# A change to a kernel

A Trainium2 kernel in raw Bass. Each change is traced through the code before it is run; then its result is given, and at the end why.

## The inputs

From the reference program:

~~~python
D_MODEL = 1024
BATCH = 1
SEQ = 512
DEPTH = 2
GRID_W = 64
D_MIX = D_MODEL
ATTN_WIDTH = D_MIX // 2
SSD_WIDTH = D_MIX - ATTN_WIDTH
HEAD_DIM = 64
N_Q_HEADS = ATTN_WIDTH // HEAD_DIM
N_KV_HEADS = 2
KV_WIDTH = N_KV_HEADS * HEAD_DIM
Q_BLOCK = 128
ROPE_THETA = 10000.0
ROPE_AXIS_DIM = HEAD_DIM // 2
SSD_HEAD_DIM = 64
SSD_HEADS = SSD_WIDTH // SSD_HEAD_DIM
SSD_GROUPS = 2
D_STATE = 128
D_CONV = 5
CONV_PAD = D_CONV // 2
CHUNK = 128
CONV_CH = SSD_WIDTH + 2 * SSD_GROUPS * D_STATE
DT_MIN = 0.001
DT_MAX = 0.1
D_IN_PROJ = ATTN_WIDTH + 2 * KV_WIDTH + SSD_WIDTH + CONV_CH + 2 * SSD_HEADS
D_FF = -(-8 * D_MODEL // (3 * 256)) * 256
EPS = 1e-6
DEPTH_2 = 1
HG_HEADS = 8
HG_HEAD_DIM = 128
HG_WIDTH = HG_HEADS * HG_HEAD_DIM
HG_CHUNK = 64
LRU_WIDTH = D_MODEL
LRU_HEADS = 8
LRU_HEAD_DIM = LRU_WIDTH // LRU_HEADS
LRU_CONV = 4
LRU_C = 8.0
CONV_WIDTH = D_MODEL
CONV_KERNEL = 31
N_BRANCH = 3
D_FF_2 = 2816
_first_inputs = second_inputs
_narrow_inputs = second_inputs
def setup_inputs(seed=0):
    out = dict(first_inputs(seed))
    for name, value in second_inputs(seed + 1).items():
        if name != "x":
            out[name + "_2"] = value
    return out
def setup_inputs(seed=0):
    import zlib
    import numpy as np
    out = dict(_drawn_inputs(seed))
    spreads = {}
    factors = {'q_norm_w': 8.0,
     'k_norm_w': 8.0,
     'cv_dw_b_2': 3.15,
     'cv_ln_g_2': 5.155,
     'cv_ln_b_2': 5.108}
    for name, (base, spread) in spreads.items():
        noise = np.random.default_rng([zlib.crc32(name.encode()), seed]).standard_normal(out[name].shape)
        drawn = base * np.exp(spread * noise) if base else spread * noise
        out[name] = __import__('jax').numpy.asarray(drawn.astype(out[name].dtype))
    for name, factor in factors.items():
        out[name] = (out[name] * factor).astype(out[name].dtype)
    return out
~~~

## The kernel

This version passes the check below. Parts that the changes do not touch are left out, as marked.

~~~python
import numpy as np
import concourse.bass as bass
from concourse import mybir
F32 = mybir.dt.float32
F32R = mybir.dt.float32r
U8 = mybir.dt.uint8
ALU = mybir.AluOpType
ACT = mybir.ActivationFunctionType
AX = mybir.AxisListType.X
P = 128
T = 512
D = 1024
DT = 8
FT = 22
NH = 8
CH = 4
# ... lines 17 to 23 left out
TAPS = 31
# ... lines 25 to 29 left out
WIDE = 400
# ... lines 31 to 114 left out
    return at, n
# ... lines 116 to 134 stand in the diff
    "silu": (("act", 0.6),), "fhi": (("act", 0.62),), "zsilu": (("act", 0.95),), "conv0": (("act", 0.69),),
# ... lines 136 to 144 left out
    "low": (("dve", 1.23),), "ulo": (("dve", 0.75),), "scale": (("dve", 0.75),), "hlo": (("dve", 0.7),), "acc": (("dve", 0.7),),
    "gs": (("dve", 0.7),), "mul": (("dve", 0.7),), "flo": (("dve", 0.7),), "add": (("dve", 1.5),), "xscale": (("dve", 0.75),),
    "conv": (("dve", 3.2),), "dt": (("act", 0.5), ("dve", 0.9)), "rcs": (("dve", 1.5),), "rope": (("dve", 1.4),), "xtd": (("dve", 0.7),),
# ... lines 148 to 154 stand in the diff
    "ylo": (("dve", 0.7),), "tap": (("dve", 0.75),), "xbt": (("dve", 2.5),), "ldecay": (("act", 0.7),), "lclip": (("dve", 1.1),),
    "llog": (("act", 1.4),), "ldiff": (("dve", 0.7),), "lmult": (("act", 0.65),), "lscan": (("dve", 1.95),), "yl": (("dve", 0.7),), "merge": (("dve", 1.1),),
    "hrow": (("pe", 0.36),), "hadd": (("dve", 0.9),), "hsq": (("act", 0.45),), "hsum": (("pe", 0.5),),
# ... lines 158 to 163 stand in the diff
    **dict.fromkeys("root hroot hsq rroot dta ex dexp gsq exp small rln dd eb roroot ldecay llog lmult croot".split(), LOG_EXP),
    **dict.fromkeys("silu zsilu xsilu cvsilu qsilu gsilu".split(), "silu"),
# ... lines 166 to 169 left out
PR_OF = [i % 3 if i < 8 else (3, 4, 2, 0, 1)[(i - 8) % 5] for i in range(4 * NH)]
# ... lines 171 to 173 left out
class Order:
# ... lines 175 to 180 left out
        self.bank, self.after = {}, {}
        self.emptied, self.bank_end, self.held = {b: [] for b in range(8)}, [0.0] * 8, set()
        self.ring = {"main": (0, 1, 2, 3), "side": (4, 5, 6, 7)}
        self.next_load = self.next_split = self.next_slot = 0
        self.used = 0
        self.slot_of, self.final, self.low, self.rhs, self.token = {}, {}, {}, {}, {}
# ... lines 187 to 189 left out
        self.chains, self.filler, self.pace = [], [], 0.1
    def add(self, *step):
        group = GROUP.get(step[0], step[0])
        self.count[group] = self.n[step] = self.count.get(group, 0) + 1
        self.steps.append(step)
        t = self.now
        if FUNCTIONS.get(step[0], self.functions) != self.functions:
            self.functions = FUNCTIONS[step[0]]
            self.engine_end["act"] += 1.28
        for engine, us in TIMES.get(step[0], ()):
            t = self.engine_end[engine] = max(t, self.engine_end[engine]) + us
            if engine == "pe":
                self.now = t
            t += HANDOVER
        self.end[step] = t
        return step
    def take(self, key, ring="main"):
# ... lines 207 to 209 left out
        self.bank[key], self.after[key] = b, self.emptied[b]
    def free(self, key, *evictions):
        b = self.bank[key]
        self.held.discard(b)
        self.emptied[b] = list(evictions)
        self.bank_end[b] = max(self.end[step] for _, step in evictions)
# ... lines 216 to 226 left out
        self.low[k] = self.add("low", k)
# ... lines 228 to 239 left out
    def spawn(self, chain):
        self.chains.append([self.now, chain])
# ... lines 242 to 266 left out
    def run(self, ready=None):
        while self.chains and not (ready and ready()):
            chain = min(self.chains, key=lambda c: c[0])
            if chain[0] > self.now:
                self.fill(chain[0])
                self.now = max(self.now, chain[0])
            self.resume(chain)
    def until(self, *steps):
        while any(self.end.get(s, self.now + 1) > self.now for s in steps):
            yield 0.1
# ... lines 277 to 322 left out
    def chunk(self, p, c):
        if c == CH - 1:
            self.release()
# ... lines 326 to 331 stand in the diff
            self.take((*p, c))
        for b in range(CH // 2):
            self.take((*p, "rest", b), "side")
# ... lines 335 to 365 left out
    def sum_ahead(self):
# ... lines 367 to 369 left out
        self.take(("sum", 8, 1), "side")
        self.add("sumx", 8)
    def mean_square(self, m):
# ... lines 373 to 379 stand in the diff
        yield self.add("sum", m)
# ... lines 381 to 453 left out
    def rotated(self, l, t):
# ... lines 455 to 461 left out
        if t > 0:
            yield from self.until(("rope", l, t - 1))
        root = self.add("rroot", l, t)
        self.free(("rmm", l, t), ("act_rooted", root))
# ... lines 466 to 478 stand in the diff
# ... lines 479 to 503 left out
    def pair_chunk(self, l, u):
# ... lines 505 to 514 left out
        self.take(("pv", l, u), "side")
        yield self.add("pv", l, u)
        self.free(("pv", l, u), ("dve_yv", self.add("yv", l, u)))
# ... lines 518 to 524 stand in the diff
                yield from self.until(("exp", l, 2 * u - 3))
# ... lines 526 to 541 left out
    def to_tokens(self, l):
# ... lines 543 to 546 left out
        for i in range(2):
            self.take(("xT", l, i), "side")
            last = self.add("xT", l, i)
# ... lines 550 to 590 left out
    def ssd_decay(self, l):
        yield from self.until(("rope", l, 4))
        self.add("limits", l)
        for d in range(2):
            for g in range(2):
                yield from self.room()
                self.take(("run", l, d, g), "side")
                run = self.add("run", l, d, g)
# ... lines 599 to 640 left out
    def ssd_gate(self, l, c, offs):
# ... lines 642 to 647 left out
        ytc = self.add("ytc", l, c)
# ... lines 649 to 672 left out
    def block1(self, l):
        self.add("tables", l)
        self.spill(l)
# ... lines 676 to 700 stand in the diff
        for c in IN_ORDER:
            if c < 10:
                raw(2 + t, c * P)
                self.spawn(self.rotated(l, t))
                t += 1
            else:
# ... lines 707 to 713 stand in the diff
        self.run(lambda: ("yv", l, NH // 2 * CH - 1) in self.n and ("yb", l, CH - 1) in self.n)
# ... lines 715 to 719 left out
        self.ring.update(main=(0, 1, 2, 3), side=(4, 5, 6, 7))
# ... lines 721 to 725 left out
    def recurrences(self, *pair):
# ... lines 727 to 731 left out
        for k in range(len(LEVELS) + 1):
# ... lines 733 to 739 left out
            for i in pair:
                last = self.add("lp", i, k)
# ... lines 742 to 745 left out
    def crossed(self, j):
# ... lines 747 to 777 left out
        yield ry
# ... lines 779 to 785 stand in the diff
            self.free(("lp", j, k), ("act_half", self.add("half", j)))
# ... lines 787 to 835 left out
    def lru(self, j):
# ... lines 837 to 840 left out
        if j > 0:
# ... lines 842 to 848 stand in the diff
            self.take(("gates", j, i), "side")
# ... lines 850 to 864 left out
    def center(self):
# ... lines 866 to 885 left out
        self.free(("cmm",), ("act_rooted", root))
        yield root
# ... lines 888 to 894 stand in the diff
            yield from self.added(("cacc", j - 2))
        yield self.add("cen", j)
        yield self.add("csq", j)
        if j > 0:
            if j > 1:
# ... lines 900 to 906 stand in the diff
        yield self.add("cvsilu", j)
# ... lines 908 to 912 left out
    def branch(self, x, j):
        self.product(("bg", x, j), ("H", 6), "w_in_mix_2", 0, 8192 + x * D + j * P)
        self.free(("bg", x, j), ("act_bsig", self.add("bsig", x, j)))
        if x == 0 and j == 0:
            self.run(lambda: ("ylo", 7) in self.n)
# ... lines 918 to 924 stand in the diff
# ... lines 925 to 933 left out
        self.ring.update(main=(0, 1, 2, 3, 4, 5), side=(6, 7))
# ... lines 935 to 939 left out
        self.ring.update(main=(0, 1, 2, 3), side=(4, 5, 6, 7))
# ... lines 941 to 1024 left out
def build(nc, xkeep, stream, xin, vecs, consts, masks, limits, rope, hbias, gates, out):
# ... lines 1026 to 1030 left out
    def sb(name, kib, shape, dt=F32):
        return nc.alloc_sbuf_tensor_at(name, [P] + shape, dt, offset=base + int(kib * K))
# ... lines 1033 to 1052 left out
    ACC = sb("ACC", 204, [T])
    SQF, SQ, HF = two_by_two("SQF", 74)
# ... lines 1055 to 1061 left out
    RQ = sb("RQ", 0, [4, T])
    ROT = sb("ROT", 148, [2, T])
    COS = sb("COS", 152, [T])
# ... lines 1065 to 1072 stand in the diff
    NM = sb("NM", 206, [8])
    RSM = sb("RSM", 206.0625, [8])
    RIN = sb("RIN", 206.125, [8])
    DTR = sb("DTR", 206.25, [CH, 16])
    SGB = sb("SGB", 74, [4, T])
# ... lines 1078 to 1101 left out
    QB, KB = (QKF[:, i * T:(i + 2) * T].rearrange("p (a b) -> p a b", a=2) for i in (0, 2))
    GB = sb("GB", 12, [2, T])
    YL = sb("YL", 0, [DT, T])
# ... lines 1105 to 1110 left out
    SGA = sb("SGA", 152, [2, T])
# ... lines 1112 to 1115 left out
    CU = sb("CU", 164, [DT, T])
    VH = sb("VH", 180, [CH, D])
    MG = sb("MG", 180, [DT, T])
# ... lines 1119 to 1129 left out
    PS = [nc.alloc_psum_tensor(f"PS{i}", [P, 512], F32) for i in range(8)]
# ... lines 1131 to 1133 left out
    S = {name: nc.alloc_semaphore(name) for name in SIGNALS}
    s_head, s_con, s_rope, s_hb, s_out, s_spill, s_lim, s_keys = (nc.alloc_semaphore(x) for x in ("s_head", "s_con", "s_rope", "s_hb", "s_out", "s_spill", "s_lim", "s_keys"))
# ... lines 1136 to 1140 left out
    PRS = (PR[:, 0, :], PR[:, 1, :], SGB[:, 1, :], RQ[:, 3, :], RQ[:, 0, :])
# ... lines 1142 to 1167 left out
    def first_and_last(j, h):
# ... lines 1169 to 1174 stand in the diff
        return x.rearrange("p (h d) -> p h d", h=8)
# ... lines 1176 to 1180 left out
        def wait_ge(self, sem, value):
            if self.passed.get(id(sem), 0) < value:
                self.passed[id(sem)] = value
                self.engine.wait_ge(sem, value)
# ... lines 1185 to 1206 left out
    def tensor_engine(e):
# ... lines 1208 to 1217 left out
        for step in o.steps:
# ... lines 1219 to 1274 left out
            elif kind == "zrow":
# ... lines 1276 to 1278 left out
                out, rest = PS[o.bank[*p, c]][:, 0:WIDE], PS[o.bank[*p, "rest", c // 2]]
                rest = rest[:, 256 * (c % 2):256 * (c % 2) + 256]
# ... lines 1281 to 1418 left out
            elif kind == "yb":
                l, c = a
                q.wait_ge(S["act_ytc"], n["ytc", l, c])
                transposes(step, [YTS[c % 2][:, i * P:(i + 1) * P] for i in range(4)]).then_inc(S["pe_yb"], 1)
            elif kind == "zT":
                l, i = a
                q.wait_ge(S["dve_zout"], n["zout", l, CH - 1])
                transposes(step, [Z[:, c, i * P:(i + 1) * P] for c in range(CH)]).then_inc(S["pe_turn"], 1)
            elif kind == "qk":
# ... lines 1428 to 1443 stand in the diff
                m = u // CH
                emptied(q, step)
                q.wait_ge(S["act_v"], n["v", l])
                q.wait_ge(S["act_pt"], n["pta", l, 2 * u + 1])
# ... lines 1448 to 1452 left out
            elif kind == "lp":
                j, k = a
                emptied(q, step)
                left, right = KB[:, j % 2, :], QB[:, j % 2, :]
# ... lines 1457 to 1522 left out
    def scalar_engine(e):
# ... lines 1524 to 1535 left out
        for step in o.steps:
# ... lines 1537 to 1554 left out
            elif kind == "sq":
# ... lines 1556 to 1565 left out
                if m == 5:
                    e.activation(HF[:, 1, :] if j == 0 else SQ[:, 1, :], X[:, j, :], ACT.Square, scale=VEC[:, NORM_COLUMN[4] + j:NORM_COLUMN[4] + j + 1])
                    dst = ACC[:, :] if j == 0 else SQ[:, 0, :]
                else:
                    dst = ACC[:, :] if j == 0 else SQ[:, j % 2, :]
# ... lines 1571 to 1600 left out
            elif kind == "hhi":
                m, j = a
                q.wait_ge(S["dve_scale"], n["scale", m, j])
                q.wait_ge(S["pe_slot"], o.slot_of[o.after[step]] + 1)
                e.copy(HHI[:, j, :], HF[:, j % 2, :]).then_inc(S["act_xhigh"], 1)
            elif kind == "silu":
                f, j = a
                q.wait_ge(S["dve_gs"], n["gs", f, j])
                e.activation(SQ[:, j % 2, :], SQ[:, j % 2, :], ACT.Silu).then_inc(S["act_silu"], 1)
            elif kind == "fhi":
                f, j = a
                q.wait_ge(S["dve_mul"], n["mul", f, j])
# ... lines 1613 to 1620 stand in the diff
                e.activation(Z[:, c, 0:WIDE], PS[o.bank["z", l, c]][:, 0:WIDE], ACT.Silu, scale=RSC[:, c:c + 1])
                e.activation(Z[:, c, WIDE:T], rest, ACT.Silu, scale=RSC[:, c:c + 1]).then_inc(S["act_zsilu"], 1)
            elif kind == "dt":
                l, = a
                done(q, ("z", l))
                for b in range(CH // 2):
                    rest = PS[o.bank["z", l, "rest", b]][:, :].rearrange("p (c t) -> p c t", c=2)
                    t = e.copy(DTR[:, 2 * b:2 * b + 2, :], rest[:, :, 240:256])
                t.then_inc(S["act_dt"], 1)
            elif kind == "conv0":
                l, j = a
                done(q, ("xbc", l, j))
                e.activation(XBC[:, j, :], PS[o.bank["xbc", l, j]][:, :], ACT.Copy, scale=col(l, "cw", 16 + j)).then_inc(S["act_conv0"], 1)
            elif kind == "xsilu":
                l, j = a
                q.wait_ge(S["dve_conv"], n["conv", l, j])
# ... lines 1637 to 1645 stand in the diff
                done(q, ("z", l))
                q.wait_ge(S["act_rooted"], n["root", 2 * l])
# ... lines 1648 to 1650 left out
                t.then_inc(S["act_v"], 1)
            elif kind == "rsq":
                l, t = a
                q.wait_ge(S["act_raw"], n["raw", l, 2 + t])
# ... lines 1655 to 1657 left out
                e.activation(SGB[:, 0, :], RQ[:, (2 + t) % 4, :], ACT.Square).then_inc(S["act_square"], 1)
            elif kind == "rroot":
                l, t = a
                if t > 0:
# ... lines 1662 to 1667 stand in the diff
                q.wait_ge(S["pe_turn"], n["xT", l, b])
                if b == 1:
                    e.copy(XST[:, 1:4, 0:P], got[:, 0:3 * P].rearrange("p (c t) -> p c t", t=P))
                    e.copy(XST[:, 1, P:2 * P], got[:, 3 * P:4 * P]).then_inc(S["act_xta"], 1)
                elif b == 2:
                    e.copy(XST[:, 2:4, P:2 * P], got[:, 0:2 * P].rearrange("p (c t) -> p c t", t=P))
                    e.copy(XST[:, 1, 2 * P:4 * P], got[:, 2 * P:4 * P]).then_inc(S["act_xta"], 1)
                else:
                    e.copy(XST[:, 2:4, 2 * P:4 * P], got[:, :].rearrange("p (c t) -> p c t", t=2 * P)).then_inc(S["act_xta"], 1)
# ... lines 1677 to 1714 left out
            elif kind == "yz":
                l, i = a
                q.wait_ge(S["pe_turn"], n["zT", l, i])
                e.activation(YHI[:, 4 + i, :], PS[o.bank["zT", l, i]][:, :], ACT.Copy, scale=col(l, "sn", i)).then_inc(S["act_yz"], 1)
            elif kind == "exp":
                l, i = a
                k = i % 8
                q.wait_ge(S["dve_max"], n["max", l, i])
# ... lines 1723 to 1736 stand in the diff
                q.wait_ge(S["pe_turn"], n["pT", l, i])
                if u >= 2:
                    q.wait_ge(S["pe_pv"], n["pv", l, u - 2])
                e.copy(PT[:, u % 2, i % 2, :, :].rearrange("p k q -> p (k q)"), PS[o.bank["pT", l, i]][:, :]).then_inc(S["act_pt"], 1)
            elif kind == "yv":
# ... lines 1742 to 1744 left out
                e.copy(YHI[:, u // CH, at_], PS[o.bank["pv", l, u]][:, 0:P]).then_inc(S["act_yv"], 1)
# ... lines 1746 to 1827 left out
            elif kind == "cv0":
# ... lines 1829 to 1832 left out
                e.activation(CVA[:, j % 2, :], CU[:, j, :], ACT.Identity, bias=vec("cvb", j),
                             scale=vec("cvw", 8 * (TAPS - 1) + j)).then_inc(S["act_cv0"], 1)
# ... lines 1835 to 1878 left out
            elif kind == "bsig":
                x, j = a
                done(q, ("bg", x, j))
                if x < 2:
                    dst = SGA[:, j % 2, :]
# ... lines 1884 to 1920 left out
    def vector_engine(e):
# ... lines 1922 to 1929 left out
        for step in o.steps:
# ... lines 1931 to 2039 left out
            elif kind == "conv":
                l, j = a
                q.wait_ge(S["act_conv0"], n["conv0", l, j])
                acc, src = XBC[:, j, :], PS[o.bank["xbc", l, j]]
# ... lines 2044 to 2058 left out
            elif kind == "rcs":
                l, t = a
                q.wait_ge(s_rope, 32 * (l + 1))
                q.wait_ge(S["act_raw"], n["raw", l, 2 + t])
                q.wait_ge(s_turn[t % 2], 64 * ((3 - t % 2) * l + t // 2 + 1))
                if t > 0:
                    q.wait_ge(S["dve_rope"], n["rope", l, t - 1])
                w = QNS if t else col(l, "kn", 0, 2)
                e.scalar_tensor_tensor(SGB[:, 2, :], RQ[:, (2 + t) % 4, :], w[:, 0:1], COS[:, :], ALU.mult, ALU.mult)
# ... lines 2068 to 2078 stand in the diff
                e.tensor_copy(XST[:, 0, :], PS[o.bank["xT", l, b]][:, :]).then_inc(S["dve_xtd"], 1)
# ... lines 2080 to 2166 left out
                e.tensor_tensor(by_head(YB[:, :]), by_head(PS[o.bank["off", l, c, d]][:, :]),
                                heads_by(EX[:, 2 + d, c, 8 * d:8 * d + 8]), ALU.mult).then_inc(S["dve_goff"], 1)
# ... lines 2169 to 2174 left out
                settle(e.tensor_tensor(YA[:, :], YA[:, :], PS[o.bank["yb", l, c]][:, :], ALU.add))
# ... lines 2176 to 2196 left out
                e.tensor_reduce(NM[:, k:k + 1], PS[o.bank["qk", l, i]][:, :], AX, ALU.max, negate=True).then_inc(S["dve_max"], 1)
# ... lines 2198 to 2259 left out
            elif kind == "up":
                j, k = a
                qk, kk = QB[:, j % 2, :], KB[:, j % 2, :]
# ... lines 2263 to 2265 left out
                    e.tensor_tensor(qk, qk, totals(j, 1), ALU.mult).then_inc(S["dve_up"], 1)
# ... lines 2267 to 2273 left out
                    e.tensor_tensor(x, x, over, ALU.mult).then_inc(S["dve_up"], 1)
# ... lines 2275 to 2278 left out
                    e.tensor_scalar(kk[:, 0:P], kk[:, 0:P], total[:, 1:2], None, ALU.mult).then_inc(S["dve_up"], 1)
# ... lines 2280 to 2350 left out
            elif kind == "yls":
                x, j = a
                src = (YL, CU, MG)[x - 1][:, j, :]
# ... lines 2354 to 2380 left out
    def gpsimd_engine(e):
        q = Waits(e)
        for step in o.steps:
# ... lines 2384 to 2400 left out
            elif kind == "ya":
# ... lines 2402 to 2408 left out
                    q.wait_ge(S["dve_zout"], n["zout", l, c - 2])
# ... lines 2410 to 2415 stand in the diff
                    done(q, ("hf", j))
                    e.memset(SAD[:, j, :, :], 0.0)
                    e.memset(SAC[:, j, :, :], 0.0).then_inc(S["pool_sac"], 1)
    def sync_engine(e):
        q = Waits(e)
        e.dma_start(VEC[:, 0:DT], vecs[:, 0:DT]).then_inc(s_head, 16)
        for step in o.steps:
# ... lines 2423 to 2429 left out
            elif kind == "load":
# ... lines 2431 to 2434 left out
                src = stream[offset[k]:offset[k] + P * size].rearrange("(p n) -> p n", p=P)
                e.dma_start(WR[:, k % RAW, 0:size], src).then_inc(s_w[k % RAW], 16)
            elif kind == "tables":
# ... lines 2438 to 2441 left out
                e.dma_start(SIN[:, :], rope[:, T:2 * T]).then_inc(s_rope, 16)
            elif kind == "swap":
                l, t = a
                q.wait_ge(S["act_raw"], n["raw", l, 2 + t])
                if t > 1:
                    q.wait_ge(S["dve_rope"], n["rope", l, t - 2])
                for i in range(0, P, 64):
                    e.dma_start(ROT[i:i + 32, t % 2, :], RQ[i + 32:i + 64, (2 + t) % 4, :]).then_inc(s_turn[t % 2], 16)
# ... lines 2450 to 2459 stand in the diff
                e.dma_start(MSF[:, :, :], masks).then_inc(s_hb, 16)
            elif kind == "gwload":
                j, = a
                if j < 2:
                    q.wait_ge(S["dve_up"], n["up", 6, LAST])
# ... lines 2465 to 2479 left out
def shape_constants():
# ... lines 2481 to 2492 left out
    half = 16
# ... lines 2494 to 2500 left out
    rope = np.concatenate([np.cos(ang), sign * np.sin(ang)], 1).astype(np.float32)
    return consts.astype(np.float32), masks, limits, rope
def kernel(**inputs):
# ... lines 2504 to 2547 left out
# ... lines 2548 to 2554 stand in the diff
# ... lines 2555 to 2562 left out
~~~

## The check

Each version is built for the chip and then run in the instruction-level simulator with its race detector on. The run must end, and the outputs must be finite and agree with the reference within bounds. A version can fail by a data race, a semaphore race, a deadlock, NaN or inf, wrong values, a read of memory that it has not written, or a refusal by the build. The simulator fills memory that was never written with NaN and refuses most reads of bytes that still belong to an earlier tile. The race detector takes semaphore waits and drains, with what follows from them, as order. Queue order serves between TensorE's matmuls and transposes, except in the row-tile case below; on another engine it does not order a compute instruction's write after an earlier compute instruction's read, whatever the distance. It also counts as data races, when nothing orders them, two engines on one PSUM bank and 32-partition quadrant, reads included; two matmuls from different row tiles of one tiling mode into one bank and quadrant; and two Pool instructions in which different Q7 cores both read or both write the same 16 partitions, the cores being counted from each operand's start partition. A wait on an engine's compute instruction covers its earlier compute instructions. Most reads of SBUF or PSUM bytes last written under another tensor's name are refused, padding included.

## Change 1, to the kernel above

~~~diff
--- before.py
+++ after.py
@@ -116,19 +116,19 @@
 SIGNALS = (
     "act_bsig act_bt act_ca act_cbsig act_chain act_conv0 act_cv0 act_cvout act_cvsilu act_dexp act_half act_spread "
     "act_ex act_exp act_fk act_ga act_gact act_gelu act_gln act_gm act_gsilu act_gsq act_high act_lx "
-    "act_mu act_prs act_own act_pt act_qsilu act_raw act_root5 act_rooted act_silu act_sof act_square act_tanh act_v act_xb0 "
+    "act_mu pool_prs act_own act_pt act_qsilu act_raw act_root5 act_rooted act_silu act_sof act_square act_tanh act_v act_xb0 "
     "act_xhigh act_uhi act_xsilu act_xta act_yv act_yz act_zsilu dve_acc dve_add dve_cen dve_chain dve_conv dve_cscale "
     "dve_cu dve_da dve_dt dve_gd dve_gi dve_goff dve_gs dve_gt dve_gyb dve_hv dve_low dve_mask "
     "dve_macc dve_cacc dve_max dve_merge dve_mul dve_nrm dve_own dve_pick dve_runb pe_run dve_rf dve_rf0 "
     "dve_rcs dve_root5 dve_rope dve_ry dve_scale dve_stadd dve_tap dve_ulo dve_w dve_w45 dve_xbt dve_xc dve_xd dve_xlow dve_xscale "
     "dve_xtd pool_ya dve_yl dve_yv dve_yz dve_zout pe_cums pe_dec pe_gates pe_lp pe_off pe_ones pe_pv pe_qk "
-    "pe_ro pe_sc pe_half pe_slot pe_st pe_token pe_turn pe_yb pe_yt act_ytc pool_sac pe_far pe_near dve_up dve_tots dve_warm act_dt "
+    "pe_ro pe_sc pe_half pe_slot pe_st pe_token pe_turn pe_yb pe_yt act_ytc pool_sac pe_far pe_near dve_up dve_tots dve_warm act_dt act_qhigh dve_qlow "
 ).split()
 TIMES = {
     "row": (("pe", 0.68),), "zrow": (("pe", 0.9),), "trow": (("pe", 1.36),), "sum": (("pe", 0.9),), "sumx": (("pe", 0.86),),
     "rmm": (("pe", 0.86),), "swap": (("sp", 1.8),), "kdup": (("sp", 3.0),), "xT": (("pe", 0.45),), "bT": (("pe", 0.45),),
     "zT": (("pe", 0.45),), "cums": (("pe", 0.6),), "st": (("pe", 0.87),), "sc": (("pe", 0.45),),
-    "run": (("pe", 0.9),), "runa": (("dve", 0.75),), "runb": (("dve", 0.75),), "dec": (("pe", 1.0),), "off": (("pe", 0.87),), "yt": (("pe", 1.75),), "ytc": (("act", 0.6),), "yb": (("pe", 0.45),), "qk": (("pe", 1.2),), "pT": (("pe", 0.45),),
+    "run": (("pe", 0.9),), "runa": (("dve", 0.75),), "runb": (("dve", 0.75),), "dec": (("pe", 1.0),), "off": (("pe", 0.87),), "yt": (("pe", 1.75),), "ytc": (("act", 0.6),), "yb": (("pe", 0.45),), "qk": (("pe", 0.92),), "qhi": (("act", 1.15),), "qlo": (("dve", 1.3),), "pT": (("pe", 0.45),),
     "pv": (("pe", 0.95),), "lp": (("pe", 0.65),), "near": (("pe", 0.45),), "far": (("pe", 0.9),), "ro": (("pe", 2.1),), "romm": (("pe", 0.86),),
     "gates": (("pe", 1.72),), "mean": (("pe", 0.86),), "cmm": (("pe", 0.86),), "macc": (("dve", 0.7),), "cacc": (("dve", 0.7),),
     "high": (("act", 1.04),), "uhi": (("act", 0.71),), "hhi": (("act", 0.62),), "sq": (("act", 0.61),), "root": (("act", 1.4),),
@@ -148,7 +148,7 @@
     "dta": (("dve", 0.3), ("act", 0.5), ("dve", 0.2), ("act", 0.3), ("dve", 1.0)), "dte": (("dve", 0.4),),
     "xd": (("dve", 0.7),), "stadd": (("dve", 1.0),), "mask": (("dve", 0.7),), "xc": (("dve", 1.4),),
     "w": (("dve", 0.7),), "ya": (("pool", 1.1),), "goff": (("dve", 1.5),), "gyb": (("dve", 1.5),), "zout": (("dve", 0.7),),
-    "yz": (("act", 0.65), ("dve", 0.75)), "max": (("dve", 0.7),), "nrm": (("dve", 0.2),), "prs": (("act", 0.66),),
+    "yz": (("act", 0.65), ("dve", 0.75)), "max": (("dve", 0.7),), "nrm": (("dve", 0.2),), "prs": (("pool", 1.1),),
     "yv": (("act", 0.35), ("dve", 0.35)), "hv": (("dve", 0.75),),
     "cu": (("dve", 0.7),), "rf": (("dve", 1.1),), "tots": (("dve", 1.8),), "up": (("dve", 0.75),),
     "pick": (("dve", 0.45),), "spread": (("act", 0.8),), "half": (("act", 0.8),), "ry": (("dve", 1.6),),
@@ -158,6 +158,9 @@
     "hroot": (("act", 1.0),), "hscale": (("dve", 0.42),),
     "yls": (("dve", 0.7),), "cen": (("dve", 0.7),), "cscale": (("dve", 0.7),),
 }
+DELAY = {"v": 1.0, "zsilu": 2.0, "pace1": 4.0, "pace2": 6.0, "turned": 1.2, "ss": 1.6, "hsum": 1.6, "picked": 0.3, "lru": 3.0,
+         "sq": 0.6, "third": 0.8, "merged": 0.7, "until": 0.1}
+MAIN_BANKS = (5, 6, 7)
 HANDOVER = 0.2
 LOG_EXP = "natural_log_exp_and_others"
 FUNCTIONS = {
@@ -326,6 +329,15 @@
         else:
             self.tokens += 1
             self.token[p, c] = self.tokens
+    def tokens_taken(self, l):
+        z, dt = ("z", l), self.add("dt", l)
+        yield DELAY["v"]
+        v = self.add("v", l)
+        for c in (2, 3, 0, 1):
+            yield DELAY["zsilu"]
+            self.free((*z, c), ("act_zsilu", self.add("zsilu", l, c)))
+            if c % 2:
+                self.free((*z, "rest", c // 2), ("act_zsilu", ("zsilu", l, c)), ("act_v", v), ("act_dt", dt))
     def product_wide(self, p, rhs, name, i, c0, rescaled):
         self.rhs[p] = rhs
         for c in range(CH):
@@ -373,7 +385,7 @@
         yield from self.until(("acc", m, DT - 1))
         count = 2 if m in (*TOKEN_NORM, 5) else 1
         if m == 5:
-            yield 1.6
+            yield DELAY["ss"]
         yield from self.room(count)
         for t in range(count):
             self.take(("sum", m, t), "side")
@@ -466,13 +478,15 @@
         yield root
         yield from self.until(("rcs", l, t))
         yield self.add("rope", l, t)
+        yield self.add("qhi", l, t)
+        yield self.add("qlo", l, t)
         if t == 0:
             yield self.add("kdup", l)
     def turned(self, l, t):
         if t > 1:
             yield from self.added(("rope", l, t - 2))
         yield self.add("swap", l, t)
-        yield 1.2
+        yield DELAY["turned"]
         if t > 0:
             yield from self.added(("rope", l, t - 1))
         self.add("rcs", l, t)
@@ -518,7 +532,7 @@
     def attention(self, l):
         yield from self.until(("v", l))
         for u in range(NH // 2 * CH):
-            yield from self.until(("kdup", l), ("rope", l, 1 + u // 4))
+            yield from self.until(("kdup", l), ("qlo", l, 1 + u // 4))
             if u >= 1:
                 yield from self.added(("qk", l, u - 1))
             if u >= 2:
@@ -676,25 +690,20 @@
         self.advance(SPL)
         if l == 1:
             self.add("w45")
-        self.pace = 4.0
+        self.pace = DELAY["pace1"]
         self.spawn(self.mean_square(2 * l))
         z = ("z", l)
         self.product_wide(z, ("U", 2 * l), "w_in", l, 640, RESCALED[l])
         self.add("qns", l)
-        dt = self.add("dt", l)
-        for c in range(CH):
-            self.free((*z, c), ("act_zsilu", self.add("zsilu", l, c)))
-        v = self.add("v", l)
-        for b in range(CH // 2):
-            self.free((*z, "rest", b), ("act_zsilu", ("zsilu", l, 2 * b + 1)), ("act_v", v), ("act_dt", dt))
+        self.spawn(self.tokens_taken(l))
         def raw(t, c0):
             self.product(("raw", l, t), ("H", 2 * l), "w_in", l, c0)
             taken(t)
         def taken(t):
             if t == 6:
-                self.run(lambda: ("kdup", l) in self.n)
+                self.run(lambda: ("qlo", l, 0) in self.n)
             self.free(("raw", l, t), ("act_raw", self.add("raw", l, t)))
-        self.ring.update(main=(4, 5, 6), side=(0, 1, 2, 3, 7))
+        self.ring.update(main=MAIN_BANKS, side=tuple(b for b in range(8) if b not in MAIN_BANKS))
         for chain in (self.to_tokens, self.ssd_states, self.attention):
             self.spawn(chain(l))
         t = 0
@@ -707,7 +716,7 @@
                 self.product(("xbc", l, c - 10), ("H", 2 * l), "w_in", l, c * P)
                 self.spawn(self.conv(l, c - 10))
         self.ring.update(main=tuple(range(8)), side=tuple(range(8)))
-        self.pace = 6.0
+        self.pace = DELAY["pace2"]
         self.run(lambda: ("xsilu", l, 7) in self.n)
         for chain in (self.ssd_decay, self.ssd_scores, self.ssd_rows):
             self.spawn(chain(l))
@@ -779,7 +788,7 @@
         yield self.add("yhi", j)
         self.add("ylo", j)
     def picked(self, j, k):
-        yield 0.3
+        yield DELAY["picked"]
         if k == len(LEVELS):
             if j >= 2:
                 yield from self.added(("ro", j - 2))
@@ -842,7 +851,7 @@
             yield from self.added(("xbt", j - 1))
         yield self.add("xb0", j)
         yield self.add("xbt", j)
-        yield 3.0
+        yield DELAY["lru"]
         yield from self.added(("gwload", j))
         yield from self.room(2)
         for i in range(2):
@@ -888,7 +897,7 @@
         for j in range(8):
             self.spawn(self.third(j))
     def squared(self, j):
-        yield 0.6 * j
+        yield DELAY["sq"] * j
         if j >= 1:
             yield from self.added(("cen", j - 1))
         if j >= 3:
@@ -900,7 +909,7 @@
                 yield from self.added(("cacc", j - 1))
             self.add("cacc", j)
     def third(self, j):
-        yield 0.8 * j
+        yield DELAY["third"] * j
         yield self.add("cscale", j)
         if j > 0:
             yield from self.added(("cvsilu", j - 1))
@@ -918,7 +927,7 @@
         self.product(("br", x, j), ("split", x) if x else ("heads",), "w_branch_2", x, j * P)
         self.spawn(self.merged(x, j))
     def merged(self, x, j):
-        yield 0.7
+        yield DELAY["merged"]
         if j > 0:
             yield from self.added(("merge", x, j - 1))
         self.free(("br", x, j), ("dve_merge", self.add("merge", x, j)))
@@ -1065,8 +1074,8 @@
     SIN = sb("SIN", 154, [T])
     Z = sb("Z", 156, [CH, T])
     XBC = sb("XBC", 164, [DT, T])
-    Q = sb("Q", 180, [4, T])
-    KD = sb("KD", 188, [2, T])
+    QS = (sb("QS", 180, [4, T], F32R), sb("QS2", 207.5, [4, T], F32R))
+    KDS = (sb("KDH", 188, [2, T], F32R), sb("KDL", 215.5, [2, T], F32R))
     V = sb("V", 192, [CH, P])
     PR = sb("PR", 194, [2, T])
     PT = sb("PT", 198, [2, 2, CH, P])
@@ -1169,6 +1178,16 @@
         at_ = j % 2 * T + h
         x = QKF[:, at_:at_ + 2 * (2 * T - h)].rearrange("p (w x) -> p w x", w=2)[:, :, 0:T]
         return x.rearrange("p w (n z) -> p n w z", z=2 * h)[:, :, :, 0:h]
+    def query(h):
+        return QS[h // 4][:, h % 4, :]
+    def halves(l, t):
+        src = RQ[:, (2 + t) % 4, :]
+        for i, half in enumerate((slice(0, 64), slice(64, P))):
+            if t == 0:
+                yield src[half, :], KDS[0][half, i, :], KDS[1][half, i, :]
+            else:
+                both = query(2 * t - 2 + i)
+                yield src[half, :], both[half, :], both[64 - 64 * i:P - 64 * i, :]
     def heads_by(x, count=8, width=64):
         return x.unsqueeze(2).to_broadcast([P, count, width])
     def by_head(x):
@@ -1428,16 +1447,16 @@
                 l, u = a
                 m, c = u // CH, u % CH
                 q.wait_ge(s_keys, 64 * (l + 1))
-                q.wait_ge(S["dve_rope"], n["rope", l, 1 + m])
+                q.wait_ge(S["dve_qlow"], n["qlo", l, 1 + m])
                 for i in range(2):
                     emptied(q, ("qk", l, 2 * u + i))
-                    half = slice(64 * i, 64 * i + 64)
-                    t = e.matmul(PS[o.bank["qk", l, 2 * u + i]][:, :], Q[half, m, c * P:(c + 1) * P], KD[half, m // 2, :],
-                                 start=True, stop=True)
+                    out, left = PS[o.bank["qk", l, 2 * u + i]][:, :], query(2 * m + i)[:, c * P:(c + 1) * P]
+                    e.matmul(out, left, KDS[0][:, m // 2, :], start=True, stop=False)
+                    t = e.matmul(out, left, KDS[1][:, m // 2, :], start=False, stop=True)
                 t.then_inc(S["pe_qk"], 1)
             elif kind == "pT":
                 l, i = a
-                q.wait_ge(S["act_prs"], n["prs", l, i])
+                q.wait_ge(S["pool_prs"], n["prs", l, i])
                 transposes(step, [PRS[PR_OF[i]][:, k * P:(k + 1) * P] for k in range(CH)]).then_inc(S["pe_turn"], 1)
             elif kind == "pv":
                 l, u = a
@@ -1613,8 +1632,6 @@
                 e.copy(FHI[:, j, :], HF[:, j % 2, :]).then_inc(S["act_xhigh"], 1)
             elif kind == "zsilu":
                 l, c = a
-                if c == 0:
-                    q.wait_ge(s_spill, 16 * (l + 1))
                 done_chunk(q, ("z", l), c | 1)
                 q.wait_ge(S["act_rooted"], n["root", 2 * l])
                 rest = PS[o.bank["z", l, "rest", c // 2]][:, 256 * (c % 2):256 * (c % 2) + T - WIDE]
@@ -1637,9 +1654,10 @@
                 e.activation(XBC[:, j, :], XBC[:, j, :], ACT.Silu, bias=col(l, "cb", j)).then_inc(S["act_xsilu"], 1)
             elif kind == "raw":
                 l, t = a
+                q.wait_ge(s_spill, 16 * (l + 1))
                 done(q, ("raw", l, t))
                 if t == 6:
-                    q.wait_ge(s_keys, 64 * (l + 1))
+                    q.wait_ge(S["dve_qlow"], n["qlo", l, 0])
                 e.copy(RQ[:, t % 4, :], PS[o.bank["raw", l, t]][:, :]).then_inc(S["act_raw"], 1)
             elif kind == "v":
                 l, = a
@@ -1662,6 +1680,14 @@
                     q.wait_ge(S["dve_rope"], n["rope", l, t - 1])
                 q.wait_ge(S["pe_ones"], n["rmm", l, t])
                 inverse_root(RRS[:, :], PS[o.bank["rmm", l, t]][:, :], 64, vec("eps"), "act_rooted")
+            elif kind == "qhi":
+                l, t = a
+                q.wait_ge(S["dve_rope"], n["rope", l, t])
+                if t == 0 and l > 0:
+                    q.wait_ge(S["pe_qk"], n["qk", l - 1, NH // 2 * CH - 1])
+                for src, high, low in halves(l, t):
+                    last = e.copy(high, src)
+                last.then_inc(S["act_qhigh"], 1)
             elif kind == "xta":
                 l, b = a
                 got = PS[o.bank["xT", l, b]]
@@ -1723,14 +1749,9 @@
                 if i in PR_BEFORE:
                     q.wait_ge(S["pe_turn"], n["pT", l, PR_BEFORE[i]])
                 elif i >= 8:
-                    q.wait_ge(S["dve_rope"], n["rope", l, 2])
+                    q.wait_ge(S["dve_qlow"], n["qlo", l, 2])
                 e.activation(PRS[PR_OF[i]], PS[o.bank["qk", l, i]][:, :], ACT.Exp, bias=NM[:, k:k + 1],
                              accum_out=RSM[:, k:k + 1]).then_inc(S["act_exp"], 1)
-            elif kind == "prs":
-                l, i = a
-                k = i % 8
-                q.wait_ge(S["dve_nrm"], n["nrm", l, i // 2])
-                e.activation(PRS[PR_OF[i]], PRS[PR_OF[i]], ACT.Copy, scale=RIN[:, k:k + 1]).then_inc(S["act_prs"], 1)
             elif kind == "pta":
                 l, i = a
                 u = i // 2
@@ -2068,11 +2089,17 @@
                 e.scalar_tensor_tensor(SGB[:, 3, :], ROT[:, t % 2, :], w[:, 1:2], SIN[:, :], ALU.mult, ALU.mult).then_inc(S["dve_rcs"], 1)
             elif kind == "rope":
                 l, t = a
-                dst = Q[:, t - 1, :] if t else RQ[:, 2, :]
+                dst = RQ[:, (2 + t) % 4, :]
                 q.wait_ge(S["dve_rcs"], n["rcs", l, t])
                 settle(e.tensor_tensor(SGB[:, 2, :], SGB[:, 2, :], SGB[:, 3, :], ALU.add))
                 q.wait_ge(S["act_rooted"], n["rroot", l, t])
                 e.tensor_tensor(dst, SGB[:, 2, :], RRS[:, :], ALU.mult).then_inc(S["dve_rope"], 1)
+            elif kind == "qlo":
+                l, t = a
+                q.wait_ge(S["act_qhigh"], n["qhi", l, t])
+                for src, high, low in halves(l, t):
+                    last = e.tensor_tensor(low, src, high.bitcast(F32), ALU.subtract)
+                last.then_inc(S["dve_qlow"], 1)
             elif kind == "xtd":
                 l, b = a
                 q.wait_ge(S["pe_turn"], n["xT", l, 1])
@@ -2410,6 +2437,11 @@
                 else:
                     q.wait_ge(S["pe_st"], n["st", l, 2, 1])
                 e.tensor_tensor(by_head(YA[:, :]), by_head(XST[:, c, :]), heads_by(col(l, "dsk", 0, 8)), ALU.mult).then_inc(S["pool_ya"], 1)
+            elif kind == "prs":
+                l, i = a
+                k = i % 8
+                q.wait_ge(S["dve_nrm"], n["nrm", l, i // 2])
+                e.tensor_scalar(PRS[PR_OF[i]], PRS[PR_OF[i]], RIN[:, k:k + 1], None, ALU.mult).then_inc(S["pool_prs"], 1)
             elif kind == "rf":
                 j, = a
                 if j < 2:
@@ -2450,10 +2482,10 @@
                     e.dma_start(ROT[i + 32:i + 64, t % 2, :], RQ[i:i + 32, (2 + t) % 4, :]).then_inc(s_turn[t % 2], 16)
             elif kind == "kdup":
                 l, = a
-                q.wait_ge(S["dve_rope"], n["rope", l, 0])
-                for g in range(2):
-                    for half in (slice(0, 64), slice(64, P)):
-                        e.dma_start(KD[half, g, :], RQ[64 * g:64 * g + 64, 2, :]).then_inc(s_keys, 16)
+                q.wait_ge(S["dve_qlow"], n["qlo", l, 0])
+                for keys in KDS:
+                    e.dma_start(keys[64:P, 0, :].bitcast(F32), keys[0:64, 0, :].bitcast(F32)).then_inc(s_keys, 16)
+                    e.dma_start(keys[0:64, 1, :].bitcast(F32), keys[64:P, 1, :].bitcast(F32)).then_inc(s_keys, 16)
             elif kind == "vectors":
                 q.wait_ge(S["pe_slot"], o.final["out", 4, 7] + 1)
                 e.dma_start(HB[:, :], hbias).then_inc(s_hb, 16)
@@ -2548,7 +2580,7 @@
     hbias = np.ascontiguousarray(np.broadcast_to(a["b_in_mix_2"][0, 2048:3072][None, :], (P, D)))
     gates = np.ascontiguousarray(a["lru_gate_w_2"][0].transpose(1, 2, 0, 3).reshape(8, P, 256))
     consts, masks, limits, rope = shape_constants()
-    nc = _bacc.Bacc("TRN2", target_bir_lowering=False, num_devices=1)
+    nc = _bacc.Bacc("TRN2", target_bir_lowering=False, num_devices=1, dynamic_dma_scratch_size=4096)
     arrays, args = {}, []
     for name, v in (("stream", stream), ("xin", xin), ("vecs", vecs), ("consts", consts), ("masks", masks), ("limits", limits),
                     ("rope", rope), ("hbias", hbias), ("gates", gates)):
~~~

### Trace

1. The hunks in order.
- `SIGNALS`: `act_prs` becomes `pool_prs`; `act_qhigh` and `dve_qlow` are new.
- `TIMES`: `qk` is shorter, `qhi` is ACT, `qlo` is DVE, `prs` is Pool. `DELAY` and `MAIN_BANKS = (5, 6, 7)` are new.
- `tokens_taken`: `dt`, `v`, then `zsilu` in order 2, 3, 0, 1, with the PSUM bank frees.
- `rotated` adds `qhi` and `qlo` before `kdup`; `attention` waits for `qlo`.
- `block1`: the z evictions become a chain; ring main is 5,6,7 and side 0..4; `raw` 6 runs after `qlo` 0.
- Several literals become `DELAY` entries of the same value.
- `Q`, `KD` become `QS` and `KDS`, four F32R tensors, two of them at 207.5 and 215.5 KiB.
- `query` and `halves` are index helpers. `qk` does two F32R matmuls per head.
- The `s_spill` wait moves from `zsilu` to `raw`. `raw` 6 and `exp` (i >= 8) wait on `dve_qlow`.
- `rope` writes `RQ[:, (2 + t) % 4, :]`. `prs` goes to Pool. `kdup` copies KDS halves.
- The builder gets `dynamic_dma_scratch_size=4096`.

2. Space. `QS2` takes 4 * 512 * 4 = 8192 bytes from 207.5 KiB to 215.5. `KDL` takes 4096 bytes to 219.5 KiB = 224768. The Trainium skill's SBUF page gives 224 KiB active and a 16 KiB descriptor scratch, so formerly 208 KiB. With 4096 bytes of scratch the end is 229376 - 4096 = 225280, leaving 512 bytes for `base`. Before, a tensor ending at 207.5 KiB left the same 512 bytes. The value of `base` and the last old tensor are in omitted lines. Every DMA printed is issued by sync, so a smaller Pool descriptor ring harms none of them. The printed part shows no overflow.

3. Does the split product equal q·k? For t = 0, i = 0 puts rows 0:64 into `KDS[0][0:64, 0]`; i = 1 puts rows 64:128 into `KDS[0][64:128, 1]`; the low parts go likewise to `KDS[1]`. `kdup` copies `keys[0:64, 0]` to 64:128 and `keys[64:P, 1]` to 0:64. Each group then fills all 128 partitions, twice over. For t = 1, i = 1, `query(1)` has the high part in 64:128 and the low part in `64 - 64:128 - 64`, which is 0:64. The contraction over 128 rows with `KDS[0]` gives (qh + ql)·kh, and with `KDS[1]` gives (qh + ql)·kl. Their sum is the full product. Head 2m+i comes from t = m + 1: `query(2 * t - 2 + i)`. Group `m // 2` is as before. Values are right to better than one F32R rounding.

4. The PSUM group: `start=True, stop=False`, then `start=False, stop=True`, same bank, same columns, consecutive on TensorE. The first clears the bits and the second adds. Both use all 128 rows, so no row tiles differ. It closes.

5. Operand legality. `qlo` reads `src[half]` and `high.bitcast(F32)`, both starting at partition 0 or both at 64; the Vector page's hazard of two SBUF inputs in different quadrants does not arise. The output alone starts 64 partitions away. The DMAs bitcast both sides to F32, so no cast occurs; the DMA page says a float32r destination otherwise casts, which is GpSimd-only. Whether the builder objects to F32R operands with halves moved by an F32 DMA is not stated by the Trainium skill; the moved bits were already rounded by `e.copy` or by the subtract's F32R output.

6. `rope` in place on RQ. t = 1: raw 3 is in slot 3. Readers are the `swap` DMA, `rsq` and `rcs`. `rcs` waits `s_turn`, so the swap has landed. `rope` waits `dve_rcs` and `act_rooted` for `rroot`, which waits `pe_ones` for `rmm`, the sum over the square. All readers precede the write. Slots for t = 0..4 are 2, 3, 0, 1, 2. Slot 2 is refilled by raw 6, which waits `dve_qlow` for `qlo` 0, and that waits `act_qhigh`. Both readers of the key are finished, and `self.run(lambda: ("qlo", l, 0) in self.n)` puts that step earlier in order. No cycle.

7. `exp` on RQ: i = 8 writes slot 3 (t = 1), i = 9 slot 0 (t = 2). The wait on `qlo` 2 covers `qlo` 1 as well, provided 1 precedes 2 in order. Chain 2 adds `rroot` only after `rope` 1 ends, then `rope`, `qhi`, `qlo`, while chain 1 adds `qhi` and `qlo` at once. At u = 4 `attention` requires `("qlo", l, 2)`, so the wait points backwards.

8. Keys semaphore: two tensors times two DMAs of 16 make 64 per layer; `qk` waits `64 * (l + 1)`. Layer 1's increments start after `qlo` 1,0, which follows `qhi` 1,0, which waits the last `qk` of layer 0. Layer 0's count of 64 had been waited by that `qk`, so no mixed increments. The same wait protects QS, because later `qhi` steps are on the same ACT queue behind it and `qlo` follows them by `act_qhigh`.

9. `prs` on Pool. Which orders came free from ACT before? `nrm` u rewrites `RIN[k]` read by `prs` of i - 8. Its lines are omitted, but a necessary input is the exp sum. `exp` i waits `pT` of the slot's former user: i = 7 waits `pT` 4 and i = 13 waits `pT` 8. `pT` waits `pool_prs` of the same index, and a wait covers Pool's earlier compute instructions. For u = 4, `exp` 9 follows `exp` 7, hence `prs` 4 and below are done; `prs` 0 and 1 are what matters. For u = 6, `exp` 13 covers `prs` 8; 4 and 5 are needed. At the end (i = 31), `pT` 26 covers 22 and 23. RSM is protected likewise. The read of PRS after `exp` goes through `dve_nrm`. No operand is in PSUM, and all start at partition 0, so each Q7 core keeps its own partitions.

10. Pool queue cycle? In the printed lines `ya` waits on DVE or PE steps and `prs` on `nrm`. Each refers to a step that its chain places earlier, and all engines walk `o.steps`, so a cycle would need a forward wait. None shows.

11. `tokens_taken`. Could `v` or `zsilu` precede `root` on ACT? Formerly `zsilu` was added right after the product with the same `act_rooted` wait; now it is later still. Counts per layer become 2→1, 3→2, 0→3, 1→4. Rest bank 1 is freed with `zsilu` 3 (covers 2), bank 0 with `zsilu` 1 (covers 0); both name `v` and `dt`. A z bank taken from 0..3 stays held until its free. Consumers of `act_zsilu` and the body of `take` are omitted. A consumer using index CH - 1 for "all" would be wrong, but nothing printed does so.

12. `s_spill`. `raw` now waits `16 * (l + 1)` before writing RQ at 0. `zsilu` writes Z at 156 without it. Is the spilled X at 156? X's address is omitted. RQ at 0 sharing space with `YL` suggests the wait guarded RQ all along, through ACT's order. It does not close fully, but no printed overlap exists.

13. Correction to step 6 in scope: after `rope` 4, slots 1 and 2 are still read by `qhi` and `qlo`. `ssd_decay` starts at `rope` 4 and loads limits. A buffer on 2..6 KiB guarded only by `dve_rope` would race; its address is omitted.

14. Weighing. No certain fault is found. The riskiest new accesses are the in-place `rope` and the Pool `prs`. The first is closed by `q.wait_ge(S["act_rooted"], n["rroot", l, t])` with `dve_rcs`, the second by `q.wait_ge(S["pool_prs"], n["prs", l, i])`. What remains is aliasing in omitted lines, which could show as a data race. The forecast is that the version passes.

Verdict before the run: it passes the check (chance of passing: 71 in 100).

### Result

The version passed the check.

## Why change 1 passed

A near version failed with a data race:

~~~text
RaceCondition: Single-core race (core 0)
WRITE(RQ_74) without proper synchronization with prior op READ(X_49) that updates s_spill to 16, but this WRITE only waited on s_spill >= 0. The prior op is SDMA packets on SWDGE queue 0 (qPoolDynamic) engines 0,1,2,3,4,5,6,7,8,9,10,11,12,13,14,15 (#0 on engine 0).
Prior Instruction I-23212 :  PL DMACopy wait:S[s_x7]>=16 out=[dt.float32@xkeep_set:[[4096, 128], [1, 4096]]] in=[dt.float32@X_49_set:[[4096, 128], [1, 4096]]] queue=qPoolDynamic mode=Copy oob_is_err=True cce_op=AluOpType.bypass single_packet=False ant_dge_precooked=False  update:S[s_spill]+=16
[cut]
~~~

From that version to this one (the hunks that bear on the fault; 16 others are left out):

~~~diff
--- before.py
+++ after.py
@@ -1621,6 +1633,4 @@
             elif kind == "zsilu":
                 l, c = a
-                if c == 0:
-                    q.wait_ge(s_spill, 16 * (l + 1))
                 done_chunk(q, ("z", l), c | 1)
                 q.wait_ge(S["act_rooted"], n["root", 2 * l])
@@ -1645,7 +1655,8 @@
             elif kind == "raw":
                 l, t = a
+                q.wait_ge(s_spill, 16 * (l + 1))
                 done(q, ("raw", l, t))
                 if t == 6:
-                    q.wait_ge(s_keys, 64 * (l + 1))
+                    q.wait_ge(S["dve_qlow"], n["qlo", l, 0])
                 e.copy(RQ[:, t % 4, :], PS[o.bank["raw", l, t]][:, :]).then_inc(S["act_raw"], 1)
             elif kind == "v":
~~~

The place most easily broken is the first write into `RQ`. The message shows that its bytes are the bytes of `X`, which a Pool-queue DMA, I-23212, copies to `xkeep`; that DMA raises `s_spill` by 16 when it completes. The addresses of `X` are not printed.

In the original kernel ACT ran `zsilu` for c = 0 before any `raw`. Its wait `q.wait_ge(s_spill, 16 * (l + 1))` therefore stood in front of every `e.copy(RQ[:, t % 4, :], ...)`.

With `tokens_taken`, the `zsilu` steps become a delayed chain in the order 2, 3, 0, 1, and `raw` steps can be issued before c = 0. The near version kept the wait under `if c == 0`; its own order of the `zsilu` steps is not printed. Its message says the write to `RQ_74` "only waited on s_spill >= 0". The writer is not named, but `raw` is the first printed writer of `RQ`, and the wait added there is the one that the message misses.

This version puts the wait at the head of every `raw`, which takes 16 for l = 0 and 32 for l = 1. The later writers of `RQ` (`rope`, `exp`, `prs`) come after `raw` through waits.

The deciding rule is in the check and the message: a compute instruction's write over bytes that a DMA still reads must be ordered after that DMA by semaphore waits or drains, or what follows from them; here that is the wait on `s_spill`. The DMA page gives the full increment as the point at which the data has landed. The near version on a chip was not run.

The trace in hindsight. The forecast was right. Step 12 held the deciding place: it said "the wait guarded RQ all along, through ACT's order" but left it open, because the address of `X` is left out, and it did not show how the order 2, 3, 0, 1 makes the move necessary. Step 14 then ranked `rope` and `prs` as riskiest. The message settles that `X` and `RQ` overlap.

Step 5 is false in "The output alone starts 64 partitions away": for t = 0 the low part goes to `KDS[1][half, i, :]`, on the source's own partitions.

Step 2 reckoned only with the DMAs that sync issues; the message shows that the spill is a Pool-queue DMA, which does use the smaller descriptor ring.

The pass settles for the check the doubts of steps 2, 5, 11 and 13 about `base`, F32R operands, users of `act_zsilu` and the 2 to 6 KiB buffer. Those steps rested on left-out lines or unstated builder rules.

To carry over. When steps that carry a semaphore wait are delayed or reordered, list the later reads and writes on that engine which relied on the wait by queue position, and check that a wait that orders them still stands at or before the first of them.
